# A change to a kernel

A Trainium2 kernel in raw Bass. Each change is traced through the code before it is run; then its result is given, and at the end why.

## The inputs

From the reference program:

~~~python
D_MODEL = 1024
BATCH = 1
SEQ = 256
DEPTH = 2
GRID_W = 64
CTX_LEN = 256
N_MIXERS = 2
N_MAMBA = (DEPTH + 1) // 2
N_HYENA = DEPTH // 2
DEEPNORM_ALPHA = (2 * DEPTH) ** 0.25
DEEPNORM_BETA = (8 * DEPTH) ** -0.25
LN_EPS = 1e-5
RMS_EPS = 1e-5
SSM_INNER = 2 * D_MODEL
SSM_HEAD_DIM = 64
SSM_HEADS = SSM_INNER // SSM_HEAD_DIM
SSM_GROUPS = 4
SSM_STATE = 128
SSM_CHUNK = 128
SSM_CONV = 3
SSM_CONV_DIM = SSM_INNER + 2 * SSM_GROUPS * SSM_STATE
SSM_IN_DIM = SSM_INNER + SSM_CONV_DIM + 2 * SSM_HEADS
HYENA_ORDER = 2
HYENA_SHORT = 3
HYENA_EMB = 33
HYENA_FF = 64
HYENA_INNER_MLPS = 2
HYENA_STEEP_DECAY = 0.3
HYENA_GENTLE_DECAY = 1.5
HYENA_TARGET = 1e-2
HYENA_NORM_EPS = 1e-6
PEER_HEADS = 8
PEER_NKEYS = 128
PEER_EXPERTS = PEER_NKEYS * PEER_NKEYS
PEER_DK = 256
PEER_TOPK = 16
PEER_BLOCK = 128
kernel_name = 'hybrid_ssd_hyena_peer_dit'
~~~

The reference program's inputs, by name, type and shape:

~~~text
x: float32 [1, 256, 1024]
c: float32 [1, 1024]
ctx: float32 [1, 256, 1024]
c_ctx: float32 [1024]
ada_w: float32 [2, 1024, 6144]
ada_b: float32 [2, 6144]
ln_g: float32 [2, 2, 1024]
ln_b: float32 [2, 2, 1024]
m_w_in: float32 [1, 1024, 5184]
m_conv_w: float32 [1, 3, 3, 3072]
m_conv_b: float32 [1, 3072]
m_a_log: float32 [1, 2, 32]
m_dt_bias: float32 [1, 2, 32]
m_d: float32 [1, 32]
m_norm_w: float32 [1, 2048]
m_w_out: float32 [1, 2048, 1024]
h_w_in: float32 [1, 1024, 3072]
h_conv_w: float32 [1, 3, 3072]
h_conv_b: float32 [1, 3072]
h_f_w1: float32 [1, 33, 64]
h_f_b1: float32 [1, 64]
h_f_w2: float32 [1, 2, 64, 64]
h_f_b2: float32 [1, 2, 64]
h_f_w3: float32 [1, 64, 4096]
h_freq: float32 [1, 64]
h_bias: float32 [1, 2, 1024]
h_w_out: float32 [1, 1024, 1024]
p_wq: float32 [2, 1024, 2048]
p_k1: float32 [2, 8, 128, 128]
p_k2: float32 [2, 8, 128, 128]
p_u: float32 [2, 16384, 1024]
p_v: float32 [2, 16384, 1024]
~~~

## The kernel

This version passes the check below. Parts that the changes do not touch are left out, as marked.

~~~python
import math
from contextlib import ExitStack
import concourse.bass as bass
from concourse import mybir
F32 = mybir.dt.float32
F32R = mybir.dt.float32r
U32 = mybir.dt.uint32
ACT = mybir.ActivationFunctionType
ALU = mybir.AluOpType
AX = mybir.AxisListType
P = 128
D = 1024
KD = D // P
T = 256
TT = T // P
# ... lines 16 to 54 left out
PH = 8
NK = 128
TOPK = 16
SPECTRA_AT = ((1, 3, 7, 9, 11),) * 3 + ((1, 3, 7, 8, 9),)
SPECTRA_DONE_AT = ((6, 8, 10, 12, 14),) * 3 + ((6, 6, 8, 10, 12),)
HALVED = 5
# ... lines 61 to 72 left out
PSTEPS = TT * PH
UNITS = PSTEPS * TOPK
# ... lines 75 to 135 left out
def build_in(nc, A, out, ctx):
# ... lines 137 to 243 left out
    with ExitStack() as s:
# ... lines 245 to 248 left out
        sc = sb(s, "scores", [P, PH, TT, 2, NK])
        uv = [spare_row, sb(s, "expert_rows1", [P, 2 * D])]
        selv = sb(s, "selected_scores", [P, PSTEPS, TOPK])
        chosen = sb(s, "chosen_experts", [P, PSTEPS, TOPK], U32)
        gexp = sb(s, "gate_exponentials", [P, PSTEPS, TOPK])
        gates_ = sb(s, "expert_gates", [P, PSTEPS, TOPK])
        topv = sb(s, "top_values", [P, 2, TOPK])
        topi = sb(s, "top_indices", [P, 2, TOPK], U32)
        topf = sb(s, "top_indices_f", [P, 2, TOPK])
        gsum = sb(s, "gate_sums", [P, PSTEPS, 2])
# ... lines 259 to 261 left out
        seli = sb(s, "selected_positions", [P, TOPK], U32)
        half_index = sb(s, "half_row_indices", [P, 8, HALF_ROWS], U32)
        kT = sb(s, "keys_T", [P, NROW, P])
        left = sb(s, "scores_left", [P, 2, NK])
        cand = sb(s, "candidates", [P, TOPK * TOPK])
        cand_left = sb(s, "candidates_left", [P, TOPK * TOPK])
        pick = sb(s, "position_one_hot", [P, 2, TOPK, TOPK])
        dots = sb(s, "expert_dots", [P, PSTEPS, TOPK])
        gel = sb(s, "expert_gelu", [P, PSTEPS, TOPK])
        ew = sb(s, "expert_weights", [P, PSTEPS, TOPK])
# ... lines 272 to 275 left out
    early = sc[:, :, 0, :, :].rearrange("p r a k -> p r (a k)")
    w3 = early[:, 0:2, :]
    delta, rsn = early[:, 4:6, :], early[:, 6:8, :]
    late_scores = sc[:, PH // 2:PH, :, :, :].rearrange("p r t a k -> p (r t a k)")
# ... lines 280 to 316 left out
    def plan_peer(l):
# ... lines 318 to 324 left out
        for r in range(1, PH):
            tiled = () if l or r not in BY_TILE else (0,)
            plan.use(("q1", l, 0) if r == 1 else ("q", l, r, *tiled), 3 if r == 1 else work_ + r % 2)
            plan.use(("sc1", l, 0) if r == 1 else ("sc", l, r, *tiled), 6 + r % 2)
# ... lines 329 to 340 left out
        for i in range(4):
            if l == 0 and i % 2 == 0:
                plan.use(("q", l, BY_TILE[i // 2], 1), work_)
                plan.use(("sc", l, BY_TILE[i // 2], 1), work_ + 1)
# ... lines 345 to 377 left out
    for c in range(2):
        for g in range(GROUPS):
            first = (c, g) == (0, 0)
            plan.use(("yoff", c, g, 0), 5 if first else 0)
            plan.use(("yoff", c, g, 1), 6 if first else 1)
            plan.use(("cb", c, g), 4 if first else 2)
            for d in range(2):
                plan.use(("seg", c, g, d, 0), (0 if first else 4) + 2 * d)
                plan.use(("seg", c, g, d, 1), (1 if first else 5) + 2 * d)
# ... lines 387 to 499 left out
        before = l * ((UNITS - 1 - slot) // UVR + 1)
        return l * UNITS + i, slot, 16 * (before + i // UVR + 1)
    def turns(s_):
        if s_ < PSTEPS - 1:
            return [(k, PAIR) for k in range(0, TOPK, PAIR)]
        return [(k, PAIR) for k in range(0, TOPK - SINGLES, PAIR)] + [(k, 1) for k in range(TOPK - SINGLES, TOPK)]
    def turn(l, s_, k):
        single = k - (TOPK - SINGLES) if s_ == PSTEPS - 1 and k > TOPK - SINGLES else 0
        return unit(l, s_, k)[0] // PAIR + l * (SINGLES - SINGLES // PAIR) + single - single // PAIR
    def in_halves(s_, k):
        return s_ == PSTEPS - 1 and k >= TOPK - HALF_ROWS
# ... lines 511 to 528 left out
    def _(sp):
# ... lines 530 to 574 left out
        for dst, src in [
# ... lines 576 to 578 left out
        ]:
            sp.dma_start(dst, src).then_inc(sem("filter_network_in"), 16)
# ... lines 581 to 627 left out
        for h in range(2):
            src = columns("wq_blocks0", HALVED)
            sp.dma_start(query_half(h), src[:, 4 * h:4 * h + 4, :]).then_inc(sem("query_halves_in"), 16)
# ... lines 631 to 648 left out
        n, slot, landed = unit(0, PSTEPS - 1, TOPK - 1)
# ... lines 650 to 679 left out
    def _(pe):
# ... lines 681 to 793 left out
        for q in range(FRONT_TILES, XBC_CT):
# ... lines 795 to 801 left out
            elif q == 12:
                decay_sums()
            elif q == 14:
                running_sums()
            conv_transposes(q - 3 if q > FRONT_TILES else 0)
        def state_products(j, g, start, stop):
# ... lines 808 to 813 left out
            elif (j, g) == (0, GROUPS - 1):
# ... lines 815 to 896 left out
        def mixer_out(t, steps):
            for k, h in steps:
# ... lines 899 to 906 left out
                elif t and k % 2 and h:
# ... lines 908 to 970 left out
        def peer(l):
# ... lines 972 to 993 left out
            def tile_scores(r, t):
                wait_read(pe, ("q", l, r, t))
                b = begin(("sc", l, r, t))
# ... lines 997 to 999 left out
            def scores(r):
                wait_read(pe, ("q", l, r))
                b = begin(("sc", l, r))
# ... lines 1003 to 1029 left out
            def filter_products(m, second, k):
                if not second and k in (1, 8):
# ... lines 1032 to 1039 left out
                elif not second and k == 14:
# ... lines 1041 to 1045 left out
                elif second and k in SPECTRA_AT[m]:
# ... lines 1047 to 1056 left out
            for s_ in range(PSTEPS):
# ... lines 1058 to 1061 left out
                for k in range(TOPK):
                    if l == 0 and s_ == PSTEPS - 2 and k == 2:
# ... lines 1064 to 1075 left out
                    elif r < PH and k in chunks:
                        n = chunks.index(k)
                        queries(r, n // 2, 4 * (n % 2), 4 * (n % 2) + 4)
                    elif r < PH and k == chunks[-1] + 2:
# ... lines 1080 to 1231 left out
    def _(pool):
        def half_rows(l, k, h, loaded):
            slot = unit(l, PSTEPS - 1, k)[1]
# ... lines 1235 to 1237 left out
        def peer(l):
            for s_ in range(PSTEPS):
                for k in range(TOPK):
                    if s_ == 0 and k == 0:
                        pool.wait_ge(sem("first_experts_chosen"), l + 1)
                    elif k == (8 if s_ == 0 else 0):
                        pool.wait_ge(sem("experts_chosen"), l * PSTEPS + s_ + 1)
# ... lines 1245 to 1247 left out
                    elif n and n < UVR - 2:
                        pool.wait_ge(sem("out_weights_used"), n + 1)
                    elif n:
# ... lines 1251 to 1269 left out
    def _(act):
# ... lines 1271 to 1329 left out
        for q in range(XBC_CT + 2):
# ... lines 1331 to 1335 left out
            elif q == 5:
                step_exponential()
            elif q == 8:
                act.wait_ge(sem("dt_plus_one"), 1)
                f(dtw[:, 3, :], dtw[:, 2, :], ACT.Ln).then_inc(sem("dt_log"), 1)
            elif q == 13:
# ... lines 1342 to 1344 left out
            elif q == 12:
# ... lines 1346 to 1349 left out
            elif q == 16:
                copy_out("sums", sums, lambda b: b[0:2 * HEADS, :])
            elif q == XBC_CT:
                f(sums_hi, sums, ACT.Copy).then_inc(sem("sums_hi"), 1)
            elif q == XBC_CT + 1:
# ... lines 1355 to 1391 left out
        for i in range(2 * GROUPS):
            c, g = divmod(i, GROUPS)
            for d in range(2):
                if i >= 2:
                    wait_full(act, ("ydiag", *divmod(i - 2, GROUPS)))
                elif i == 1:
# ... lines 1398 to 1449 left out
        def peer(l):
# ... lines 1451 to 1454 left out
            def copy_tile_scores(r, t):
                copy_out(("sc", l, r, t), sc[:, r, t, :, :].rearrange("p a k -> p (a k)"), lambda b: b[:, 0:2 * NK])
            def copy_queries(r):
# ... lines 1458 to 1460 left out
                elif r > 2:
                    wait_full(act, ("sc1", l, 0) if r == 3 else tiled("sc", r - 2))
# ... lines 1463 to 1470 left out
            def copy_scores(r):
# ... lines 1472 to 1474 left out
                copy_out(("sc", l, r), sc[:, r, :, :, :].rearrange("p t a k -> p t (a k)"), lambda b: b[:, :].rearrange("p (t c) -> p t c", t=TT))
            def copy_first_queries(t):
                wait_full(act, tiled("sc", 2))
# ... lines 1478 to 1480 left out
            def copy_first_half_scores(a):
                copy_out(("sc0", l, 0, a), sc[:, 0, 0, a, :], lambda b: b[:, a * P:(a + 1) * P])
            def copy_first_scores(t):
                copy_out(("sc0", l, t), sc[:, 0, t, :, :].rearrange("p a k -> p (a k)"), lambda b: b[:, 0:2 * NK])
            def copy_second_queries(t):
                if t:
                    wait_full(act, ("sc", l, PH - 1) if l else tiled("sc", 3))
                copy_out(("q1", l, t), qT[1][:, :, t * P:(t + 1) * P], lambda b: b[:, 0:2 * P].rearrange("p (a t) -> p a t", a=2))
            def copy_second_scores(t):
                copy_out(("sc1", l, t), sc[:, 1, t, :, :].rearrange("p a k -> p (a k)"), lambda b: b[:, 0:2 * NK])
            def gate_exp(s_):
                act.wait_ge(sem("gate_shifted"), l * PSTEPS + s_ + 1)
                f(gexp[:, s_, :], selv[:, s_, :], ACT.Exp, accum_out=gsum[:, s_, 0:1]).then_inc(sem("gate_exp"), 1)
            def gelu(s_, k, width):
                n = unit(l, s_, k)[0]
                act.wait_ge(sem("dots_done"), n + width)
                f(gel[:, s_, k:k + width], dots[:, s_, k:k + width], ACT.Gelu).then_inc(sem("gelu_done"), 1)
            def diagonals(s_, k0, width):
                act.wait_ge(sem("expert_weights"), turn(l, s_, k0) + 1)
                for k in range(k0, k0 + width):
                    n = unit(l, s_, k)[0]
                    if n >= DIAG:
                        act.wait_ge(sem("combined"), n - DIAG + 1)
                    f(dg[n % DIAG][:, :], ident, ACT.Copy, scale=ew[:, s_, k:k + 1]).then_inc(sem("diagonal_ready"), 1)
            def lag_decay(m):
                act.wait_ge(sem("decay_rates_in"), 16 * (m // 2 + 1))
                if m:
                    act.wait_ge(sem("filter_sides"), TT * m)
                else:
                    wait_full(act, ("sc", l, PH - 1))
                for t in range(TT):
                    f(halves(dcy[t]), delta, ACT.Exp, scale=vec[:, V_LAG + t:V_LAG + t + 1]).then_inc(sem("lag_decay"), 1)
            def filter_squares(m):
                act.wait_ge(sem("filter_sides"), TT * (m + 1))
                if m:
                    wait_full(act, ("hnorm", m - 1))
                else:
                    wait_full(act, ("sc", l, PH - 1))
                for side in range(2):
                    for t in range(TT):
                        last = f(sqr[:, 2 * side + t, :], sd[:, side, t, :], ACT.Square)
                last.then_inc(sem("filter_squares"), 1)
            def norm_root(m):
                wait_read(act, ("hnorm", m))
                f(rsn, rsn, ACT.Sqrt).then_inc(sem("norm_root"), 1)
            def modulate_half(t, j):
                b = wait_full(act, ("tT", l, t, j))
                for c in range(4):
                    k = 4 * j + c
                    last = f(tT[:, k, t * P:(t + 1) * P], ps[b][:, c * P:(c + 1) * P], ACT.Identity, scale=ada[l][:, 4, k:k + 1], bias=ada[l][:, 3, k:k + 1])
                last.then_inc(read[b], 1)
            if l == 0:
                modulate_half(0, 1)
            for a in range(2):
                copy_first_half(a)
                if l:
                    copy_first_half_scores(a)
            copy_second_queries(0)
            copy_second_scores(0)
            gate_exp(0)
            if l:
                ln_root(l, 0, 1)
                gate_copy(1, 1)
            for s_ in range(PSTEPS):
                for k, width in turns(s_):
                    gelu(s_, k, width)
                    diagonals(s_, k, width)
                    if l and s_ == PH - 2 and k == 4:
                        copy_second_queries(1)
                    if l and s_ == PH - 2 and k == 6:
                        copy_second_scores(1)
                    if l == 0 and PH - 2 <= s_ < PH and k == 4:
                        wait_full(act, ("sc", l, s_))
                        copy_tile_queries(BY_TILE[s_ - PH + 2], 1)
                    if l == 0 and PH - 2 <= s_ < PH and k == 6:
                        copy_tile_scores(BY_TILE[s_ - PH + 2], 1)
                    if s_ == 2 and k == 4:
                        copy_first_scores(1)
                    if l == 0 and s_ == 3 and k == 4:
                        copy_second_scores(1)
                    if l == 0 and s_ == 0 and k == 2:
                        ln_root(0, 0, 1)
                    if l == 0 and s_ == 0 and k == 4:
                        for j in range(2):
                            modulate_half(1, j)
                    if s_ + 2 < PH and k == (10 + 2 * l if s_ == 0 else 4):
                        copy_queries(s_ + 2)
                    if s_ + 2 < PH and k == (12 + 2 * l if s_ == 0 else 6):
                        copy_scores(s_ + 2)
                    if s_ == 1 and k == 14:
                        copy_first_queries(1)
                    if l == 0 and s_ == 2 and k == 14:
                        copy_second_queries(1)
                    if s_ < PH and k == 10:
                        gate_exp(s_ + 1)
                    if s_ in (PH - 2, PH - 1) and k == 8:
                        for i in (2 * (s_ - PH + 2), 2 * (s_ - PH + 2) + 1):
                            copy_out(("ln_row", l, i), lnb[:, i // 2, (i % 2) * 512:(i % 2 + 1) * 512])
                    if l == 0 and s_ >= PH:
# ... lines 1580 to 1586 stand in the diff
                    if l and s_ == PH + 1 and k == 0:
                        ln_root(l, 1, 0)
                if PH - 1 <= s_ < PSTEPS - 2:
                    gate_exp(s_ + 2)
                if l == 0 and s_ in (PH - 1, PH + 3):
                    lag_decay((s_ - PH + 1) // 2)
        def root_table():
            f(small[:, 0, 17:18], small[:, 0, 14:15], ACT.Sqrt)
        peer(0)
        root_table()
        phase_end(act, 1)
        ln_root(0, 1, 1)
        def hyena_block(i):
            n = HYENA_BLOCKS[i]
            b = wait_full(act, ("hu", n))
            for c in range(2):
                ct = 2 * n + c
                f(hyena_u(ct), ps[b][:, c * T:(c + 1) * T], ACT.Identity, scale=vec[:, V_HCW + 24 + ct:V_HCW + 24 + ct + 1],
                  bias=vec[:, V_HCB + ct:V_HCB + ct + 1])
            if i >= 2:
                act.wait_ge(sem("hyena_conv"), i - 1)
            copy_out(("hu", n), hub[i % 2][:, :, :].rearrange("p a b -> p (a b)"))
        def signal_tokens(o, h):
            for j in (2 * h, 2 * h + 1):
                copy_out(("vtok", o, j), vtok[:, :, j * 2 * P:(j + 1) * 2 * P], lambda b: b[:, :].rearrange("p (t c) -> p t c", t=TT))
        for i in range(5):
            hyena_block(i)
        signal_tokens(0, 0)
        for i in (5, 6):
            hyena_block(i)
        signal_tokens(0, 1)
        for i in (7, 8):
            hyena_block(i)
        gate_copy(1, 0)
        hyena_block(9)
        signal_tokens(1, 0)
        hyena_block(10)
        signal_tokens(1, 1)
        hyena_block(11)
        ln_root(1, 0, 0)
        peer(1)
        ln_root(1, 1, 1)
    @block.vector
    def _(dve):
        step = Chain(sem("vector_steps"))
        V = nc.vector
        tt, ts, stt = V.tensor_tensor, V.tensor_scalar, V.scalar_tensor_tensor
        def after(n):
            dve.wait_ge(step.sem, n)
        def bc(ap, n, width):
            return ap.unsqueeze(2).to_broadcast([P, n, width])
        ada_dots_done = [0]
        def modulation_dot(l, m):
            b, half_ = divmod(m - ADA_FIRST[l], 2)
            if l == 0 and b in HELD_GATE_ROWS:
                j = HELD_GATE_ROWS.index(b)
                dve.wait_ge(sem(f"held_gate_rows{j}_in"), 16)
                weights_ = held_gate_rows[j][:, half_, :]
            elif l == 1 and m < len(CONV_DOTS):
                dve.wait_ge(sem(f"conv_dot_rows{m % 2}_in"), 16 * (m // 2 + 1))
                weights_ = conv_dot_rows[m % 2]
            elif (l, b) == (1, HELD_ROWS):
                dve.wait_ge(sem("held_rows_in"), 32)
                weights_ = held_rows[half_]
            else:
                weights_ = block_in(dve, place[f"ada{l}_rows", b])[:, half_ * D:(half_ + 1) * D]
            if ada_dots_done[0]:
                dve.wait_ge(sem("modulation_rows_used"), ada_dots_done[0])
            else:
                for h in range(2):
                    wait_read(dve, ("c_row", h))
            stt(dotj[:, :], weights_, 1.0, s_row, ALU.mult, ALU.mult,
                accum_out=ada[l][:, m // KD, m % KD:m % KD + 1]).then_inc(sem("modulation_rows_used"), 1)
            ada_dots_done[0] += 1
        def modulation_bias(l, part):
            dve.wait_ge(sem("modulation_rows_used"), ada_dots_done[0])
            o = V_AB + l * ADA_TILES + part * KD
            after(step(stt(ada[l][:, part, :], ada[l][:, part, :], 1.0 if part in (1, 4) else 0.0, vec[:, o:o + KD], ALU.add, ALU.add)))
        def fold_gain(l, pair):
            o = KD * (2 * l + pair - 1)
# ... lines 1667 to 1709 left out
        V.tensor_reduce(group_sum, ident.rearrange("p (g c) -> p c g", g=4)[:, 0:2, :], AX.X, ALU.add).then_inc(sem("group_sum_set"), 1)
# ... lines 1711 to 1725 left out
        def step_copy():
            b = wait_full(dve, "dt")
            V.tensor_copy(dtw[:, 0, :], ps[b][:, 0:256]).then_inc(read[b], 1)
# ... lines 1729 to 1742 left out
        def step_reciprocal():
            after(step(V.reciprocal(dtw[:, 4, :], dtw[:, 4, :])))
# ... lines 1745 to 1795 left out
        for q in range(XBC_CT):
            if q == 4:
                step_copy()
            elif q == 6:
                step_plus_one()
            elif q == 14:
# ... lines 1802 to 1808 left out
            elif q == 9:
                step_reciprocal()
            elif q == 10:
# ... lines 1812 to 1913 left out
        def normalize(g):
            dve.wait_ge(sem("rms_root"), g + 1)
            after(step(V.reciprocal(ss[:, 2 * g:2 * g + 2], ss[:, 16 + 2 * g:18 + 2 * g])))
# ... lines 1917 to 1941 left out
        def ln_stats(l, j, t, keys):
            if t == 0:
                if l + j == 0:
                    dve.wait_ge(sem("x_in"), 16)
                for h in range(2):
                    wait_read(dve, ("gate", l, j, h))
            gates = gate[j + l * j]
            def gated(h):
                b = wait_full(dve, keys[2 * t + h])
                tt(lnt[:, h, :], ps[b][:, :], gates[:, h * 512:(h + 1) * 512], ALU.mult).then_inc(read[b], 1)
            def added(h):
                wait_read(dve, keys[2 * t + h])
                x = xres[:, t, h * 512:(h + 1) * 512]
                after(step(stt(x, x, ALPHA, lnt[:, h, :], ALU.mult, ALU.add)))
                return step(V.bn_stats(small[:, t, 6 * h:6 * h + 6], x))
            gated(0)
            if t == 0:
                added(0)
            gated(1)
            if t:
                added(0)
            after(added(1))
            n = step(V.bn_aggr(small[:, t, 12:14], small[:, t, 0:12]))
            after(n)
            ts(small[:, t, 14:15], small[:, t, 13:14], EPS, None, ALU.add).then_inc(sem("ln_variance"), 1)
        def ln_part(l, h):
            b = wait_full(dve, ("peer_out", l, h))
            c = slice(h * 512, (h + 1) * 512)
            tt(lnt[:, h, :], ps[b][:, :], gate[1 + l][:, c], ALU.mult).then_inc(read[b], 1)
            wait_read(dve, ("peer_out", l, h))
            after(step(stt(xres[:, 0, c], xres[:, 0, c], ALPHA, lnt[:, h, :], ALU.mult, ALU.add)))
            after(step(V.bn_stats(small[:, 0, 6 * h:6 * h + 6], xres[:, 0, c])))
        def ln_variance(l):
            after(step(V.bn_aggr(small[:, 0, 12:14], small[:, 0, 0:12])))
            ts(small[:, 0, 14:15], small[:, 0, 13:14], EPS, None, ALU.add).then_inc(sem("ln_variance"), 1)
        def ln_rows(l, j):
            if j:
                for i in range(4):
                    wait_read(dve, ("ln_row", l, i))
            else:
                dve.wait_ge(sem("ln_rows_in"), 32 * (l + 1))
        def ln_norm(l, j, t):
            dve.wait_ge(sem("ln_root"), TT * (2 * l + j) + t + 1)
            m = step(V.reciprocal(small[:, t, 16:17], small[:, t, 15:16]))
            after(m)
            if j:
                ts(xres[:, t, :], xres[:, t, :], small[:, t, 12:13], small[:, t, 16:17], ALU.subtract, ALU.mult).then_inc(sem("layer_norms_done"), 1)
            else:
                for h in range(2):
                    x = xres[:, t, h * 512:(h + 1) * 512]
                    ts(x, x, small[:, t, 12:13], small[:, t, 16:17], ALU.subtract, ALU.mult).then_inc(sem("norm_halves"), 1)
        def ln_apply(l, j, t):
            ln_rows(l, j)
            n = step(tt(xres[:, t, :], xres[:, t, :], lnb[:, 0, :], ALU.mult))
            after(n)
            tt(xres[:, t, :], xres[:, t, :], lnb[:, 1, :], ALU.add).then_inc(sem("norms_applied"), 1)
            dve.wait_ge(sem("norms_applied"), TT * (2 * l + j) + t + 1)
        def ln_last(t):
            ln_rows(1, 1)
            n = step(stt(xres[:, t, :], xres[:, t, :], small[:, t, 12:13], lnb[:, 0, :], ALU.subtract, ALU.mult))
            dve.wait_ge(sem("ln_root"), TT * 3 + t + 1)
            m = step(V.reciprocal(small[:, t, 16:17], small[:, t, 15:16]))
            after(m)
            for h in range(2):
                c = slice(h * 512, (h + 1) * 512)
                stt(xres[:, t, c], xres[:, t, c], small[:, t, 16:17], lnb[:, 1, c], ALU.mult, ALU.add).then_inc(sem("out_halves"), 1)
        for m in range(5 * KD, 6 * KD):
            modulation_dot(0, m)
        modulation_bias(0, 5)
        gate_diagonal(0, 1)
        for m in range(len(CONV_DOTS), FRONT_DOTS - LATE_DOTS):
            modulation_dot(1, m)
        ln_stats(0, 0, 0, [("mout", j) for j in range(4)])
        ln_norm(0, 0, 0)
        def peer(l, keys):
            modulate_tile(("tT", l), tT, l, 1, 0, (0, 1) if l else (0,))
            if l == 0:
                for m in range(FRONT_DOTS - LATE_DOTS, FRONT_DOTS):
                    modulation_dot(1, m)
            else:
                for m in range(ADA_TILES - LAST_DOTS, ADA_TILES):
# ... lines 2023 to 2055 stand in the diff
                    n = step(ts(posr[:, 1, :], seli[:, :], 15, None, ALU.bitwise_and))
# ... lines 2057 to 2062 stand in the diff
                    n = step(tt(pick[:, :, :, :].rearrange("p n k a -> p (n k) a"), cst[:, C_IOTA, 0:TOPK].unsqueeze(1).to_broadcast([P, 2 * TOPK, TOPK]),
                                bc(posf[:, :, :].rearrange("p a k -> p (a k)"), 2 * TOPK, TOPK), ALU.is_equal))
                    after(n)
# ... lines 2066 to 2071 stand in the diff
                    last = stt(chosen[:, s_, :], pair[:, 0, :], float(NK), pair[:, 1, :], ALU.mult, ALU.add)
                    if s_ == PSTEPS - 1:
                        ends = slice(TOPK - HALF_ROWS, TOPK)
                        for h in range(2):
                            n = step(ts(posf[:, h, 0:HALF_ROWS], pair[:, 1, ends], 2.0, float(h), ALU.mult, ALU.add))
                        after(n)
                        for h in range(2):
                            last = stt(half_index[:, h, :], pair[:, 0, ends], 2.0 * NK, posf[:, h, 0:HALF_ROWS], ALU.mult, ALU.add)
                    last.then_inc(sem("experts_chosen"), 1)
                    dve.wait_ge(sem("experts_chosen"), l * PSTEPS + s_ + 1)
            def choose_first():
                for a in range(2):
                    if l:
                        wait_read(dve, ("sc0", l, 0, a))
                        for second in range(2):
                            after(best(topv[:, a, :], topi[:, a, :], sc[:, 0, 0, a, :], left[:, a, :], second == 1))
                        continue
                    b = wait_full(dve, ("sc0", l, 0, a))
                    scored = ps[b][:, a * P:(a + 1) * P]
                    after(step(V.max(topv[:, a, 0:8], scored)))
                    step(V.max_index(topi[:, a, 0:8], topv[:, a, 0:8], scored))
                    V.match_replace(left[:, a, :], topv[:, a, 0:8], scored, LOWEST).then_inc(read[b], 1)
                    wait_read(dve, ("sc0", l, 0, a))
                    after(best(topv[:, a, :], topi[:, a, :], None, left[:, a, :], True))
                choose(0, 4)
                for h in range(2):
                    after(best(selv[:, 0, :], seli[:, :], cand[:, :], cand_left[:, :], h == 1))
                    c, each = slice(8 * h, 8 * h + 8), pick[:, h, :, :]
                    step(ts(posr[:, 0, c], seli[:, c], 4, None, ALU.logical_shift_right))
                    n = step(ts(posr[:, 1, c], seli[:, c], 15, None, ALU.bitwise_and))
                    if h:
                        n0 = step(V.tensor_copy(gsum[:, 0, 1:2], selv[:, 0, 0:1]))
                    after(n)
                    n = step(V.tensor_copy(posf[:, h, :].rearrange("p (n k) -> p n k", n=2), posr[:, :, c]))
                    if h:
                        after(n0)
                        ts(selv[:, 0, :], selv[:, 0, :], gsum[:, 0, 1:2], None, ALU.subtract).then_inc(sem("gate_shifted"), 1)
                    after(n)
                    after(step(tt(each, cst[:, C_IOTA, 0:TOPK].unsqueeze(1).to_broadcast([P, TOPK, TOPK]), bc(posf[:, h, :], TOPK, TOPK), ALU.is_equal)))
                    for a in range(2):
                        part = each[:, 8 * a:8 * a + 8, :]
                        n = step(tt(part, part, topf[:, a, :].unsqueeze(1).to_broadcast([P, 8, TOPK]), ALU.mult))
                    after(n)
                    after(step(V.tensor_reduce(pair[:, h, :], each, AX.X, ALU.add)))
                    stt(chosen[:, 0, c], pair[:, h, 0:8], float(NK), pair[:, h, 8:16], ALU.mult, ALU.add).then_inc(
                        sem("experts_chosen") if h else sem("first_experts_chosen"), 1)
                    if h:
                        dve.wait_ge(sem("experts_chosen"), l * PSTEPS + 1)
            def gates_of(s_):
                dve.wait_ge(sem("gate_exp"), l * PSTEPS + s_ + 1)
                n = step(V.reciprocal(gsum[:, s_, 1:2], gsum[:, s_, 0:1]))
                after(n)
                after(step(ts(gates_[:, s_, :], gexp[:, s_, :], gsum[:, s_, 1:2], None, ALU.mult)))
            def weigh_experts(s_, k, width):
                dve.wait_ge(sem("gelu_done"), turn(l, s_, k) + 1)
                tt(ew[:, s_, k:k + width], gel[:, s_, k:k + width], gates_[:, s_, k:k + width], ALU.mult).then_inc(sem("expert_weights"), 1)
            def filter_sides(m, t):
                dve.wait_ge(sem("lag_decay"), TT * (m // 2) + t + 1)
                n = TT * m + t
                if n:
                    dve.wait_ge(sem("filter_sides"), n)
                if m and t == 0:
                    wait_full(dve, ("hspec", m - 1, 4))
                for side in range(2):
                    b = wait_full(dve, ("hflt", m, t, side))
                    tt(lnt[:, side, :], ps[b][:, :], dcy[t], ALU.mult).then_inc(read[b], 1)
                for side in range(2):
                    wait_read(dve, ("hflt", m, t, side))
                tt(sd[:, 0, t, :], lnt[:, 0, :], lnt[:, 1, :], ALU.add)
                tt(sd[:, 1, t, :], lnt[:, 0, :], lnt[:, 1, :], ALU.subtract).then_inc(sem("filter_sides"), 1)
            def filter_norm(m):
                b = wait_full(dve, ("hnorm", m))
                ts(rsn, halves(ps[b]), HY_EPS, None, ALU.add).then_inc(read[b], 1)
            def filter_reciprocal(m, i):
                dve.wait_ge(sem("norm_root"), m + 1)
                after(step(V.reciprocal(rsn[:, i, :], rsn[:, i, :])))
            def filter_spectrum(m, i):
                h, o = divmod(m, 2)
                b = wait_full(dve, ("hspec", m, i))
                tt(halves(spectrum(o, i, slice(h * 512, (h + 1) * 512))), halves(ps[b]), rsn, ALU.mult).then_inc(read[b], 1)
# ... lines 2152 to 2161 stand in the diff
            def second_tile():
                ln_stats(l, 0, 1, keys)
                ln_norm(l, 0, 1)
                if l:
                    modulate_tile(("tT", l), tT, l, 1, 1)
            choose_first()
            if l:
                second_tile()
            for s_ in range(PSTEPS):
                t = s_ // PH
                if s_ % PH == 0:
                    for h in range(2):
                        wait_full(dve, ("tn", l, t, h))
                rows_t = banks[:, 4 + 2 * t:6 + 2 * t, :].rearrange("p b c -> p (b c)")
                if s_ == 0:
                    if l == 0:
                        for piece in range(4):
                            choose(1, piece)
                    gates_of(0)
                for k, width in turns(s_):
                    for j in range(width):
                        n, slot, loaded = unit(l, s_, k + j)
                        dve.wait_ge(uv_loaded[slot], loaded)
                        if n:
                            dve.wait_ge(sem("dots_done"), n)
                        stt(prod[:, :], uv[slot][:, 0:D], 1.0, rows_t, ALU.mult, ALU.mult,
                            accum_out=dots[:, s_, k + j:k + j + 1]).then_inc(sem("dots_done"), 1)
                        if l + s_ + k + j == 0:
                            for piece in (4, 5):
                                choose(1, piece)
                    n = k // PAIR
                    if l == s_ == n == 0:
                        for piece in (6, 7):
                            choose(1, piece)
                    elif l == 0 and s_ == 0 and n < 5:
                        pass
# ... lines 2198 to 2216 stand in the diff
                        ln_apply(l, 0, s_ - 3)
                    if l == 0 and s_ == PSTEPS - 2 and k == 2:
                        for part in range(2):
                            modulation_bias(1, part)
                        fold_gain(1, 0)
                    if s_ == PH and k == 2:
                        for h in range(2):
                            wait_read(dve, ("gate", l, 1, h))
                    if s_ == PH and k in (4, 8):
                        ln_part(l, (k - 4) // 4)
                    if s_ == PH and k == 12:
                        ln_variance(l)
                    if l and s_ == PH + 1 and k == 4:
                        ln_last(0)
                    if l == 0 and s_ == PH + 1 and k == 14:
                        ln_norm(l, 1, 0)
                    if l == 0 and s_ >= PH:
                        filters(*divmod(s_ - PH, 2), k)
                if s_ < PSTEPS - 1:
                    gates_of(s_ + 1)
                if s_ % PH == PH - 1:
                    for h in range(2):
                        dve.drain().then_inc(read[4 + 2 * t + h], 1)
        peer(0, [("mout", j) for j in range(4)])
        modulate_tile(("hhT",), hhT, 1, 0, 0)
        phase_end(dve, 1)
        ln_stats(0, 1, 1, [("peer_out", 0, j) for j in range(4)])
        ln_norm(0, 1, 1)
        modulate_tile(("hhT",), hhT, 1, 0, 1)
        dots1 = [FRONT_DOTS]
        def hyena_block(i):
            m = HYENA_BLOCKS[i]
            wait_read(dve, ("hu", m))
            for c in range(2):
                ct = 2 * m + c
                u, o = hub[i % 2][:, c, :], hyena_u(ct)
                def tap(j):
                    return vec[:, V_HCW + 24 * j + ct:V_HCW + 24 * j + ct + 1]
                n = step(stt(o[:, 1:T], u[:, 0:T - 1], tap(0), o[:, 1:T], ALU.mult, ALU.add))
                after(n)
                last = stt(o[:, 0:T - 1], u[:, 1:T], tap(2), o[:, 0:T - 1], ALU.mult, ALU.add)
            last.then_inc(sem("hyena_conv"), 1)
            for _ in range(HYENA_DOTS[i]):
                modulation_dot(1, dots1[0])
                dots1[0] += 1
        def fold_signal(o, h):
            for j in (2 * h, 2 * h + 1):
                if o == 0:
                    dve.wait_ge(sem("hyena_conv"), j + 1)
                else:
                    dve.wait_ge(sem("order_done"), 2 * (j + 1))
                    wait_full(dve, ("vtok", o - 1, j))
            v, folded_ = hv[:, 4 * h:4 * h + 4, :], hsd[:, 4 * h:4 * h + 4, :]
            near, far = v[:, :, 0:P], v[:, :, T - 1:P - 1:-1]
            tt(folded_[:, :, 0:P], near, far, ALU.add)
            tt(folded_[:, :, P:T], near, far, ALU.subtract).then_inc(sem("signal_folded"), 1)
        def spectrum_products(o, h):
            for n in (2 * h, 2 * h + 1):
                fr = n % 2
                c = slice(h * 512, (h + 1) * 512)
                if o + n:
                    dve.wait_ge(sem("spectrum_done"), 8 * o + 2 * n)
                b0 = wait_full(dve, ("vs", o, n, 0))
                b1 = wait_full(dve, ("vs", o, n, 1))
                fa, fb, fg = spectrum(o, fr, c), spectrum(o, 2 + fr, c), spectrum(o, 4 if fr == 0 else 1, c)
                step(tt(ytm[:, 0, :], ps[b0][:, :], fa, ALU.mult))
                tt(ytm[:, 2, :], ps[b0][:, :], fb, ALU.mult).then_inc(read[b0], 1)
                k = step(tt(ytm[:, 1, :], ps[b1][:, :], fb, ALU.mult))
                tt(ytm[:, 3, :], ps[b1][:, :], fg, ALU.mult).then_inc(read[b1], 1)
                after(k)
                tt(Yf[:, fr, c], ytm[:, 0, :], ytm[:, 1, :], ALU.subtract).then_inc(sem("spectrum_done"), 1)
                wait_read(dve, ("vs", o, n, 0))
                wait_read(dve, ("vs", o, n, 1))
                tt(Yf[:, 2 + fr, c], ytm[:, 2, :], ytm[:, 3, :], ALU.add).then_inc(sem("spectrum_done"), 1)
        def order_gate(o, h):
            for c2 in (2 * h, 2 * h + 1):
                if o + c2:
                    dve.wait_ge(sem("order_done"), 8 * o + 2 * c2)
                b = wait_full(dve, ("inv", o, c2))
                for c in range(2):
# ... lines 2297 to 2445 left out
~~~

## The check

Each version is built for the chip and then run in the instruction-level simulator with its race detector on. The run must end, and the outputs must be finite and agree with the reference within bounds. A version can fail by a data race, a semaphore race, a deadlock, NaN or inf, wrong values, a read of memory that it has not written, or a refusal by the build. The simulator fills memory that was never written with NaN and refuses most reads of bytes that still belong to an earlier tile.

## Change 1, to the kernel above

~~~diff
--- before.py
+++ after.py
@@ -1580,7 +1580,7 @@
                         m, second = divmod(s_ - PH, 2)
                         if k == 12 and not second:
                             filter_squares(m)
-                        if k == 0 and second:
+                        if k == 2 and second:
                             if m == 0:
                                 ln_root(l, 1, 0)
                             norm_root(m)
@@ -2023,33 +2023,35 @@
                     modulation_dot(1, m)
                 modulation_bias(1, 5)
                 gate_diagonal(1, 1)
-            def best(val, idx, src, rest, second):
+            def best(val, idx, src, rest, second, between=None):
+                n = step(V.max(val[:, 8:16], rest) if second else V.max(val[:, 0:8], src))
+                if between:
+                    weigh_experts(*between)
+                after(n)
                 if not second:
-                    n = step(V.max(val[:, 0:8], src))
-                    after(n)
                     step(V.max_index(idx[:, 0:8], val[:, 0:8], src))
                     n = step(V.match_replace(rest, val[:, 0:8], src, LOWEST))
                 else:
-                    n = step(V.max(val[:, 8:16], rest))
-                    after(n)
                     n = step(V.max_index(idx[:, 8:16], val[:, 8:16], rest))
                 return n
-            def choose(s_, piece):
+            def choose(s_, piece, between=None):
                 t, r = divmod(s_, PH)
                 if piece == 0:
                     wait_read(dve, (f"sc{r}", l, t) if r <= 1 else ("sc", l, r, t) if l == 0 and r in BY_TILE else ("sc", l, r))
                 if piece < 4:
                     a = piece % 2
-                    n = best(topv[:, a, :], topi[:, a, :], sc[:, r, t, a, :], left[:, a, :], piece >= 2)
+                    n = best(topv[:, a, :], topi[:, a, :], sc[:, r, t, a, :], left[:, a, :], piece >= 2, between)
                     after(n)
                 elif piece == 4:
                     n = step(V.tensor_copy(topf[:, :, :], topi[:, :, :]))
                     shape = [P, TOPK, TOPK]
                     n = step(tt(cand[:, :].rearrange("p (a b) -> p a b", a=TOPK), topv[:, 0, :].unsqueeze(2).to_broadcast(shape),
                                 topv[:, 1, :].unsqueeze(1).to_broadcast(shape), ALU.add))
+                    if between:
+                        weigh_experts(*between)
                     after(n)
                 elif piece == 5:
-                    after(best(selv[:, s_, :], seli[:, :], cand[:, :], cand_left[:, :], False))
+                    after(best(selv[:, s_, :], seli[:, :], cand[:, :], cand_left[:, :], False, between))
                     after(best(selv[:, s_, :], seli[:, :], cand[:, :], cand_left[:, :], True))
                 elif piece == 6:
                     step(ts(posr[:, 0, :], seli[:, :], 4, None, ALU.logical_shift_right))
@@ -2057,6 +2059,8 @@
                     n0 = step(V.tensor_copy(gsum[:, s_, 1:2], selv[:, s_, 0:1]))
                     after(n)
                     n = step(V.tensor_copy(posf[:, :, :], posr[:, :, :]))
+                    if between:
+                        weigh_experts(*between)
                     after(n0)
                     ts(selv[:, s_, :], selv[:, s_, :], gsum[:, s_, 1:2], None, ALU.subtract).then_inc(sem("gate_shifted"), 1)
                     after(n)
@@ -2066,6 +2070,8 @@
                 else:
                     for a in range(2):
                         n = step(tt(pick[:, a, :, :], pick[:, a, :, :], topf[:, a, :].unsqueeze(1).to_broadcast([P, TOPK, TOPK]), ALU.mult))
+                    if between:
+                        weigh_experts(*between)
                     after(n)
                     n = step(V.tensor_reduce(pair[:, :, :], pick[:, :, :, :], AX.X, ALU.add))
                     after(n)
@@ -2152,10 +2158,10 @@
             def filters(m, second, k):
                 if not second and k in (6, 10):
                     filter_sides(m, (k - 6) // 4)
-                elif second and k == 0:
+                elif second and k == 2:
                     filter_norm(m)
-                elif second and k in (2, 4):
-                    filter_reciprocal(m, k // 2 - 1)
+                elif second and k in (4, 6):
+                    filter_reciprocal(m, k // 2 - 2)
                 for i in range(len(SPECTRA)):
                     if second and k == SPECTRA_DONE_AT[m][i]:
                         filter_spectrum(m, i)
@@ -2198,19 +2204,17 @@
                     elif l and s_ == 0 and 1 <= n < 5:
                         for piece in range(2):
                             choose(1, 2 * (n - 1) + piece)
-                    elif s_ == 1 and n < 4:
-                        for piece in range(2):
-                            choose(2, 2 * n + piece)
-                    elif 0 < s_ < PH and n < 4:
-                        choose(s_ + 1, 4 + n)
-                    elif 0 < s_ < PH - 1:
-                        choose(s_ + 2, n - 4)
-                    elif s_ == PH - 1:
-                        for piece in range(2):
-                            choose(s_ + 2, 2 * (n - 4) + piece)
-                    elif s_ >= PH and s_ + 2 < PSTEPS:
-                        choose(s_ + 2, n)
-                    weigh_experts(s_, k, width)
+                    chosen_ahead = 2 if s_ >= PH or n >= 4 or s_ == 1 else 1
+                    if s_ == 0 or s_ + chosen_ahead >= PSTEPS:
+                        weigh_experts(s_, k, width)
+                    elif s_ == 1 and n < 4 or s_ == PH - 1 and n >= 4:
+                        first = 2 * (n % 4)
+                        choose(s_ + chosen_ahead, first, (s_, k, width))
+                        choose(s_ + chosen_ahead, first + 1)
+                    elif s_ < PH:
+                        choose(s_ + chosen_ahead, (n + 4) % 8, (s_, k, width))
+                    else:
+                        choose(s_ + chosen_ahead, n, (s_, k, width))
                     if l == 0 and s_ == 0 and k == 2:
                         second_tile()
                     if s_ in (3, 4) and k == 2:
~~~

### Trace

1. The hunks, in order.
   - ACT, `peer`: `norm_root(m)`, with `ln_root(l, 1, 0)` when m is 0, moves from k 0 to k 2 of the second step of each pair. It touches `rsn` and the `hnorm` bank count.
   - DVE, `best`: the first `V.max` becomes one conditional expression. An optional `weigh_experts` is issued between that max and its `after(n)`.
   - DVE, `choose`: pieces 0 to 3 and 5 pass `between` on to `best`, and pieces 4, 6 and 7 issue it inside. It touches `ew`, `gel`, `gates_`, `gelu_done` and `expert_weights`.
   - DVE, `filters`: `filter_norm` moves from k 0 to k 2, and `filter_reciprocal` from k 2, 4 to k 4, 6.
   - DVE, main loop: the branches that pick a `choose` call are rewritten around `chosen_ahead`. The separate `weigh_experts(s_, k, width)` goes into the branches.

2. `best` and `between`. Does the new order break a dependency? `n` is the step value of the max. `weigh_experts` increments `expert_weights`, not `step`, so `after(n)` still waits for the max. `weigh_experts` writes `ew[:, s_, k:k + width]` from `gel` and `gates_`, which no piece of `choose` touches. In pieces 6 and 7, `after(n0)` and `after(n)` use values taken earlier, and `weigh_experts` never reassigns `n`. The operands are the same SBUF tiles as before.

3. Could the ACT wait inside `between` form a cycle? `weigh_experts` waits `gelu_done` ≥ `turn(l, s_, k) + 1`. The gelu needs `dots_done` for the turn, and the dots are issued before `choose`. What matters is whatever `choose` waits on before reaching `between`: in piece 0 that is `wait_read(dve, ... ("sc", l, r))`. Previously that wait also preceded `weigh_experts`, so each call's head index r decides whether ACT can copy those scores without DVE's help. This needs the index run by hand.

4. The filter moves. For m = 0, s_ = 9, DVE runs `filter_norm` at k 2, and ACT runs `norm_root` at its k 2 behind `wait_read(act, ("hnorm", m))`. DVE then runs `filter_reciprocal(m, 0)` at k 4 and `(m, 1)` at k 6, each waiting `norm_root` ≥ m + 1. The first `filter_spectrum` is at k 6 by `SPECTRA_DONE_AT`, and in that call the `elif` for the reciprocal precedes the `for i` loop, closed by `after(step(V.reciprocal(...)))`. For m = 3 the tuple starts 6, 6, which also follows the second reciprocal. Both halves of `rsn` are therefore ready. PE's first `hspec` product is at k 1 by `SPECTRA_AT`; whether its bank is that of `hnorm` stands in left-out plan lines, so that part stays open.

5. The dispatch, by hand, old against new, with turns k = 0, 2, ..., 14 (the last step ends in single turns, k = 12 to 15) and n = k // PAIR = 0 to 7.
   - s_ = 0: old, no later `elif` fires, then `weigh_experts`. New: `if s_ == 0` weighs. Equal.
   - s_ = 2, n = 0: old `choose(3, 4)`. New: `chosen_ahead` is 1 and the piece is (0 + 4) % 8 = 4, so `choose(3, 4)`. Equal.
   - s_ = 2, n = 4: old `choose(4, 0)`. New: ahead 2, piece 8 % 8 = 0. Equal.
   - s_ = 7, n = 4: old `choose(9, 0)` and `choose(9, 1)`. New: ahead 2, first = 2 * 0. Equal.
   - s_ = 8, n = 3: old `choose(10, 3)`, new the same.
   - s_ = 14 and 15: ahead 2 gives 16 and 17, not below PSTEPS = 16, so only weighing, as before.

6. s_ = 1 is the remaining trip. Old: `elif s_ == 1 and n < 4` called `choose(2, 2 * n + piece)`, the literal 2. New: `chosen_ahead = 2 if s_ >= PH or n >= 4 or s_ == 1 else 1` yields 2 through `s_ == 1`, and the branch calls `choose(s_ + chosen_ahead, first, ...)`, which is `choose(3, 0, (1, 0, 2))` at n = 0. Does anything else choose for step 2? `choose(1, ...)` runs at s_ = 0; n ≥ 4 at s_ = 1 gives `choose(3, 0..3)`; s_ = 2 gives steps 3 and 4. No call ever has s_ = 2, so head 2 is skipped and head 3 is begun one step early.

7. What does `choose(3, 0)` wait on at s_ = 1, k = 0, l = 0? t, r = 0, 3, so it waits for the read of `("sc", 0, 3)`, or of its tile form if 3 is in `BY_TILE`. ACT does that read in `copy_scores(s_ + 2)`, guarded by `k == (12 + 2 * l if s_ == 0 else 6)`: r = 3 comes at s_ = 1, k = 6. The step s_ = 0 copies only r = 2, which is what the old literal relied on. The direct call of `copy_tile_scores` in ACT's loop copies tile 1 only, and at s_ = 6 or 7.

8. Can ACT get to s_ = 1, k = 6? At s_ = 1, k = 0 it runs `gelu(1, 0, 2)`, possible since DVE has issued those dots. Then `diagonals(1, 0, 2)` waits `expert_weights` ≥ `turn(0, 1, 0) + 1` = 16 // 2 + 1 = 9. Step 0 supplied 8 increments. The ninth is the `weigh_experts(1, 0, 2)` passed as `between`, which sits in `best`, after the `wait_read` of piece 0. DVE is parked at that `wait_read`, so ACT never passes k = 0 and never copies head 3.

9. Could an earlier count release the `wait_read`? The body of `wait_read` is left out, but the key is one use of one bank with a planned count, and the copy of head 3 is the read that completes it. A second block, independent of that helper, stands behind it: at n = 3, `choose(3, 7)` increments `experts_chosen` and waits `experts_chosen` ≥ 0 * 16 + 3 + 1 = 4. Increments so far are one from `choose_first`, one from `choose(1, 7)` and one here, making 3. Only DVE increments it, so DVE would stop there in any case.

10. The other engines add no rescue. Pool waits `experts_chosen` ≥ 3 for its step 2 and cannot supply it. ACT's `gate_exp(2)` waits a `gate_shifted` count meant for step 2. None of these can raise the score-read count DVE waits for.

11. Weighing. Interleaving the weighing inside `choose` is sound, and the filter shift holds on the printed lines. The replacement of the literal 2 by `s_ + chosen_ahead`, with `s_ == 1` in the two-ahead condition, makes DVE wait at the first turn of step 1 for scores that ACT copies only after DVE's own weights. This is on every schedule and precedes any output, so wrong values from the skipped head are never reached. The forecast is that the run will hang.

Verdict before the run: it deadlocks (chance of passing: 2 in 100).

### Result

The version deadlocked.

~~~text
DeadlockException: Deadlock detected!
simulate(): machine quiescent with 20 timeline(s) still parked — deadlock:
  Core 0: ACT waits for DVE, DVE waits for ACT.
  Core 0: ACT is stuck at I-7809 (EventSemaphore, just before kernel.py:1504): expert_weights (Sem252) is 8 and must be >= 9. DVE I-11213 (TensorTensor, kernel.py:2133) would add 1, but comes 1 instruction after I-11211, where DVE is stuck; 251
~~~

## Trying a fix

Steps 6 to 8 found it. ACT's wait for `expert_weights` 9, holding 8, is `diagonals(1, 0, 2)`. DVE's I-11213 is the ninth increment, just behind the `V.max`, 1 instruction after the parked I-11211. `chosen_ahead` must be 1 for `s_ == 1` and `n < 4`. The message is cut after "251".

~~~diff
--- before.py
+++ after.py
@@ -2205,5 +2205,5 @@
                         for piece in range(2):
                             choose(1, 2 * (n - 1) + piece)
-                    chosen_ahead = 2 if s_ >= PH or n >= 4 or s_ == 1 else 1
+                    chosen_ahead = 2 if s_ >= PH or n >= 4 else 1
                     if s_ == 0 or s_ + chosen_ahead >= PSTEPS:
                         weigh_experts(s_, k, width)
~~~

Step 1 then calls `choose(2, 0..7)` in its first four turns and `choose(3, 0..3)` afterwards, as before the change; every other step keeps its targets. The scores of head 2 are copied by ACT in step 0, so the ninth weight increment arrives. The interleaved weighing stays. The remaining risk is the later `filter_norm`, now at k 2 while PE starts `hspec` at k 1, whose bank plan is left out; a pass is still likely. Chance of passing: 88 in 100.

The patched version passed the check.

The pass confirms that dropping `or s_ == 1` removes the deadlock; nothing was run on a chip. It is a cure that adds no wait: the old targets return, and the interleaved weighing and filter moves stay. It does not prove those hunks singly. The cause's "just behind the `V.max`" is inference: the message names no `V.max`. Its printed part also stops before it says what I-11211 waits for; that this is the read of head 3's scores comes from the code, and the pass agrees with it. The forecast's doubt rested on left-out bank lines. No other printed place needs mending.

## Why change 1 failed

The rule comes from the code: two in-order streams deadlock when each waits for a count that only an increment queued behind the other's wait can complete. Before the change the literal 2 kept step 1's first four turns on a head that ACT had already been told to copy in step 0. A chip would hang too, since these are real semaphore waits; the Trainium skill's page on debugging hangs lists unsatisfiable waits as a cause.

The trace in hindsight. The cause was right, and steps 6 to 8 decided it.

Step 6 is false in "head 3 is begun one step early": the old `choose(s_ + 2, n - 4)` began head 3 at s_ = 1, n = 4, so the change began it four turns early, in the same step.

Step 4 left the `hnorm`/`hspec` bank open over left-out plan lines. The patched version has the same moves and passed, which settles it in the simulator only. Steps 7 and 9 rested on the left-out `BY_TILE` and `wait_read`.

Step 9's second block, `experts_chosen` at 3 against 4, recounts correctly from the printed lines, but DVE stopped before reaching it. In the patched version the third increment is that of `choose(2, 7)`, which waits for 3.

To carry over. When a rewrite folds a literal step index into a computed offset, compare the old and new targets on every trip of each old branch, including special-cased ones. Then check that the peer engine can produce what the new index waits for without an increment queued behind that wait.
